# A change to a kernel

A Trainium2 kernel in raw Bass. Each change is traced through the code before it is run; then its result is given, and at the end why.

## The inputs

From the reference program:

~~~python
D_MODEL = 1024
BATCH = 1
SEQ = 1024
DEPTH = 2
GRID_W = 64
CTX_LEN = 256
HEAD_DIM = 64
ROPE_THETA = 10000.0
NORM_EPS = 1e-6
Q_BLOCK = 128
MIX_WIDTH = D_MODEL
A_HEADS = (MIX_WIDTH // 2) // (2 * HEAD_DIM)
A_QK = A_HEADS * 2 * HEAD_DIM
A_VDIM = 2 * HEAD_DIM
A_WIDTH = A_HEADS * A_VDIM
B_HEADS = (MIX_WIDTH // 2) // HEAD_DIM
B_WIDTH = B_HEADS * HEAD_DIM
NA_ROWS = 8
NA_COLS = 16
EVEN_IN = 2 * A_QK + A_WIDTH + 3 * B_WIDTH
C_HEADS = (MIX_WIDTH // 2) // HEAD_DIM
C_KV_HEADS = 2
C_REP = C_HEADS // C_KV_HEADS
C_Q = C_HEADS * HEAD_DIM
C_KV = C_KV_HEADS * HEAD_DIM
WINDOW = 128
D_HEADDIM = 64
D_INNER = MIX_WIDTH // 2
D_HEADS = D_INNER // D_HEADDIM
D_GROUPS = 2
D_HPG = D_HEADS // D_GROUPS
D_STATE = 128
D_CONV = 5
D_XBC = D_INNER + 2 * D_GROUPS * D_STATE
SSD_CHUNK = 128
ODD_IN = C_Q + 2 * C_KV + D_XBC + D_INNER + 2 * D_HEADS
N_EXPERTS = 16
EXPERT_FF = D_MODEL
CAPACITY_FACTOR = 2
~~~

The reference program's inputs, by name, type and shape:

~~~text
x: float32 [1, 1024, 1024]
c: float32 [1, 1024]
ctx: float32 [1, 256, 1024]
c_ctx: float32 [1024]
l0_w_mod: float32 [1024, 6144]
l0_b_mod: float32 [6144]
l0_g_pre_mix: float32 [1024]
l0_g_post_mix: float32 [1024]
l0_g_pre_ffn: float32 [1024]
l0_g_post_ffn: float32 [1024]
l0_w_in: float32 [1024, 3072]
l0_w_out: float32 [1024, 1024]
l0_lam_q1: float32 [64]
l0_lam_k1: float32 [64]
l0_lam_q2: float32 [64]
l0_lam_k2: float32 [64]
l0_subln_g: float32 [128]
l0_rpb: float32 [8, 15, 31]
l0_w_router: float32 [1024, 16]
l0_w_gate: float32 [16, 1024, 1024]
l0_w_up: float32 [16, 1024, 1024]
l0_w_down: float32 [16, 1024, 1024]
l1_w_mod: float32 [1024, 6144]
l1_b_mod: float32 [6144]
l1_g_pre_mix: float32 [1024]
l1_g_post_mix: float32 [1024]
l1_g_pre_ffn: float32 [1024]
l1_g_post_ffn: float32 [1024]
l1_w_in: float32 [1024, 2320]
l1_w_out: float32 [1024, 1024]
l1_sinks: float32 [8]
l1_conv_w: float32 [5, 1, 1024]
l1_conv_b: float32 [1024]
l1_a_log_f: float32 [8]
l1_a_log_b: float32 [8]
l1_dt_bias_f: float32 [8]
l1_dt_bias_b: float32 [8]
l1_d_skip: float32 [8]
l1_gnorm_g: float32 [512]
l1_w_router: float32 [1024, 16]
l1_w_gate: float32 [16, 1024, 1024]
l1_w_up: float32 [16, 1024, 1024]
l1_w_down: float32 [16, 1024, 1024]
~~~

## The kernel

This version passes the check below. Parts that the changes do not touch are left out, as marked.

~~~python
from contextlib import ExitStack
import math
import concourse.bass as bass
from concourse import mybir
F32 = mybir.dt.float32
I32 = mybir.dt.int32
U32 = mybir.dt.uint32
ALU = mybir.AluOpType
ACT = mybir.ActivationFunctionType
AX = mybir.AxisListType
P = 128
BANK = 512
D = 1024
KD = D // P
SEQ, CTX = 1024, 256
NTX, NTC = SEQ // P, CTX // P
NT = NTX + NTC
ROWS = SEQ + CTX
# ... lines 19 to 23 left out
START = 1
# ... lines 25 to 83 left out
        self.eng, self.sem, self.before, self.base, self.n = eng, sem, 0, 0, 0
# ... lines 85 to 89 left out
        self.before, self.n, self.per = self.before + self.n, 0, per
# ... lines 91 to 109 left out
class FirstLoads(Ahead):
    SLOTS = 4
# ... lines 112 to 128 left out
        sp = nc.sync
# ... lines 130 to 138 left out
class RestOfModulation:
    SLOTS = 4
# ... lines 141 to 154 left out
    def load(self, eng, n):
        a, k = divmod(n, KD)
        if n >= self.slots:
            eng.wait_ge(self.multiplied, START + n - self.slots + 1)
        eng.dma_start(self.places[n % self.slots], self.rest[a][0][k * P:(k + 1) * P, :]).then_inc(self.w_in[n % self.slots], 16)
# ... lines 160 to 183 left out
    def store(self, sp):
        for a in range(len(self.rest)):
            self.store_third(sp, a)
class DownAhead(Ahead):
# ... lines 188 to 194 left out
    def load(self, eng):
        for n, place in enumerate(self.places):
            eng.dma_start(place, self.thirds[0][0][n * P:(n + 1) * P, :]).then_inc(self.w_in[n], 16)
# ... lines 198 to 247 left out
def project(nc, K, begun, following, res, mod, w_in, proj, window_bias):
    ROUNDS = w_in.shape[1] // BANK
    SLOTS, ORDER, PAIRS = FirstLoads.SLOTS, FirstLoads.ORDER, FirstLoads.HALF
# ... lines 251 to 255 left out
    with Stage(nc, "proj0") as st:
# ... lines 257 to 259 left out
        shift, gain = st.sb("shift", [P, 2, KD]), st.sb("gain", [P, 2, KD])
        hT = begun.shared[:, 0:KD * ROWS].rearrange("p (k n) -> p k n", n=ROWS)
# ... lines 262 to 266 left out
        tp = [[st.ps(f"tp{s}{h}", [P, 4, P]) for h in range(2)] for s in range(2)]
        X = [st.ps(f"x{s}", [P, BANK]) for s in range(2)]
        Z, W = st.ps("z", [P, BANK]), st.ps("w", [P, BANK])
        T = tp[0]
# ... lines 271 to 288 left out
        with nc.Block() as block:
# ... lines 290 to 313 left out
            def _(pool):
# ... lines 315 to 319 left out
                for first, source in ((0, begun.sources[0]), (SEQ, begun.sources[1])):
                    pool.dma_start(res[first:first + source.shape[0], :], source).then_inc(copied, 16)
# ... lines 322 to 326 left out
            def _(act):
                def evacuate(i):
                    cond = ORDER[i] // NTX
                    act.wait_ge(tp_done, START + i + 1)
                    for k in range(HALF, KD):
                        a = nc.scalar.activation(hT[:, k, ORDER[i] * P:(ORDER[i] + 1) * P], tp[i % 2][1][:, k - HALF, :], ACT.Identity,
                                                 bias=shift[:, cond, k:k + 1], scale=gain[:, cond, k:k + 1])
                    a.then_inc(ha_done, 1)
                def normed(i):
                    s = i % SLOTS
                    act.wait_ge(xt_in[s], START + 16 * (i // SLOTS + 1))
                    nc.scalar.activation(sq[:], xt[:, s], ACT.Square, scale=D ** -0.5, accum_out=ms[:, i:i + 1]).then_inc(ms_done, 1)
                    act.wait_ge(ms_done, START + i + 1)
                    if i >= 3:
                        evacuate(i - 1)
                    act.wait_ge(rstd_done, START + i + 1)
                    if i >= 2:
                        act.wait_ge(tp_done, START + i - 1)
                    nc.scalar.activation(xn[:, i % 2], xt[:, s], ACT.Copy, scale=ms[:, i:i + 1]).then_inc(xn_done, 1)
# ... lines 346 to 365 left out
                normed(0)
                normed(1)
                act.wait_ge(vec_done, START + 4)
                evacuate(0)
                evacuate(1)
                normed(2)
                for b in range(PAIRS):
                    if b == 0:
                        keep(b)
                    if 2 * b + 3 < NT:
                        normed(2 * b + 3)
                    if b:
                        keep(b)
                    if 2 * b + 4 < NT:
                        normed(2 * b + 4)
                    elif 2 * b + 4 == NT:
                        evacuate(NT - 1)
# ... lines 383 to 391 left out
            def _(pe):
                def turn(i):
# ... lines 394 to 397 left out
                    for k in range(KD):
                        mm = nc.tensor.transpose(tp[i % 2][k // 4][:, k % 4, :], xn[:, i % 2, k * P:(k + 1) * P], K.ident[:])
                    mm.then_inc(tp_done, 1)
                def step(b, n):
# ... lines 402 to 404 left out
                    if n == 0:
# ... lines 406 to 411 left out
                        to, by, at = x, [hT[:, k, a] for k in range(HALF)], [w[:, s, k, left] for k in range(HALF)]
# ... lines 413 to 430 left out
                    elif n == 4:
                        pe.wait_ge(act_out, START + 4 * b + 3)
                        to, by, at = x, [hT[:, k, c] for k in range(HALF)], [w[:, s, k, right] for k in range(HALF)]
                    elif n == 5:
                        after(pe, dve_out, 3 * b)
                        to, by, at = W, [hT[:, HALF + k, a] for k in range(HALF)], [w[:, s, HALF + k, left] for k in range(HALF)]
                    else:
# ... lines 438 to 440 left out
                        to, by, at = x, [hT[:, HALF + k, c] for k in range(HALF)], [cols[:, s, 2, k, :] for k in range(HALF)]
# ... lines 442 to 477 left out
            def _(dve):
# ... lines 479 to 490 left out
                def row_sums(p):
                    a, c, to = tokens(p, 0), tokens(p, 1), slice(p * P, (p + 1) * P)
                    a11, a12, a21, a22 = hT[:, upper, a], hT[:, lower, a], hT[:, upper, c], hT[:, lower, c]
# ... lines 494 to 500 left out
                def turned(i):
                    t, cond = ORDER[i], ORDER[i] // NTX
                    dve.wait_ge(tp_done, START + i + 1)
                    for k in range(HALF):
                        v = nc.vector.tensor_scalar(hT[:, k, t * P:(t + 1) * P], tp[i % 2][0][:, k, :], gain[:, cond, k:k + 1],
# ... lines 506 to 534 left out
                for j in range(2):
# ... lines 536 to 538 left out
                    nc.vector.scalar_tensor_tensor(gain[:, :, at], high, 1.0, begun.g[:, at].unsqueeze(1).to_broadcast([P, 2, GROUPS]),
# ... lines 540 to 588 left out
def differential_attention(nc, K, first, following, proj, layer_idx, out, rest):
# ... lines 590 to 594 left out
    SLOTS = 3
# ... lines 596 to 611 left out
    with Stage(nc, "attn_a") as st:
# ... lines 613 to 630 left out
        S = [[st.ps(f"s{s}{m}", [P, BANK]) for m in range(2)] for s in range(2)]
# ... lines 632 to 642 left out
        with nc.Block() as block:
            @block.sync
            def _(sp):
# ... lines 646 to 654 left out
                later.load(sp, 0)
                load_qk(1)
                for n in range(1, later.slots):
                    later.load(sp, n)
# ... lines 659 to 667 left out
                later.store(sp)
# ... lines 669 to 691 left out
            def _(act):
# ... lines 693 to 726 left out
                for n in range(ITEMS):
# ... lines 728 to 741 left out
                    if n % 2:
                        for step in range(n - 1, n + 1):
                            if step + later.slots < later.steps:
                                later.load(act, step + later.slots)
# ... lines 746 to 886 left out
class WindowBias:
# ... lines 888 to 896 left out
    def spread(self, sp):
# ... lines 898 to 908 left out
        def load(h):
            if h >= 2:
                sp.wait_ge(self.win_out[h % 2], START + 48 * (h // 2))
            sp.dma_start(self.win[:, h % 2].rearrange("w (b c) -> w b c", c=GRID), skew[:, h * 15:(h + 1) * 15, 15:15 + GRID]).then_inc(self.win_in[h % 2], 16)
        load(0)
        for h in range(8):
            if h < 7:
                load(h + 1)
# ... lines 917 to 986 left out
class MixAhead(Ahead):
# ... lines 988 to 997 left out
    def load_rows(self, sp):
        first = self.from_rows[0] * P
        for slot, t in enumerate((0, NTX // 2)):
            sp.dma_start(self.ot[:, slot, :], self.mixed[t * P:(t + 1) * P, first:first + KD // 2 * P]).then_inc(self.w_in, 16)
# ... lines 1002 to 1011 left out
def local_attention(nc, K, kind, proj, sinks=None, first=None, following=None):
# ... lines 1013 to 1019 left out
    SLOTS = 4
# ... lines 1021 to 1068 left out
    with Stage(nc, "attn_" + kind) as st:
# ... lines 1070 to 1084 left out
        S = [[st.ps(f"s{s}{m}", [P, BANK]) for m in range(2)] for s in range(2)]
# ... lines 1086 to 1103 left out
        with nc.Block() as block:
            @block.sync
            def _(sp):
# ... lines 1107 to 1142 left out
                for i in range(PAIRS):
# ... lines 1144 to 1148 left out
                    if i == 1:
# ... lines 1150 to 1156 left out
                        following.load_rows(sp)
# ... lines 1158 to 1406 left out
def mix_out(nc, name, K, first, tiles, mixed, mod, g_post, g_pre, res, normed, moe, listed, down=None):
# ... lines 1408 to 1414 left out
    with Stage(nc, name) as st:
# ... lines 1416 to 1430 left out
        hT = st.sb("hT", [P, KD, P])
# ... lines 1432 to 1436 left out
        gain = st.sb("gain", [P, 2, KD])
# ... lines 1438 to 1450 left out
        (wr_in, late_in, vec_in, vec_done, to_done, o_out, mm_done, act_out, dve_out, cols_done, sums_done, ms1, rs1, r_done, x_done, ms2, rs2, xn_done, tx_done, hv, ha,
         strips_done, strips_out, l_done, mx_done, ex_done, aff_done, at_done, af_done, filled, zeros_in, dve_step, pool_step) = (st.sem(n) for n in (
             "wr_in late_in vec_in vec_done to_done o_out mm_done act_out dve_out cols_done sums_done ms1 rs1 r_done x_done ms2 rs2 xn_done tx_done hv ha "
             "strips_done strips_out l_done mx_done ex_done aff_done at_done af_done filled zeros_in dve_step pool_step").split())
        o_in, x_in, x_out, n_out = ([st.sem(f"{n}{s}") for s in range(2)] for n in ("o_in", "x_in", "x_out", "n_out"))
# ... lines 1456 to 1467 left out
        with nc.Block() as block:
            @block.sync
            def _(sp):
                def load(n):
                    slot, at = n % 2, tokens(n)
                    if n >= 2:
                        sp.wait_ge(to_done, START + n - 1)
                    sp.dma_start(ot[:, slot, :], mixed[at, ROWS0:ROWS0 + HALF * P]).then_inc(o_in[slot], 16)
                def load_residual(n):
                    slot, at = n % 2, tokens(n)
                    if n >= 2:
                        sp.wait_ge(xn_done, START + n - 1)
                        sp.wait_ge(x_out[slot], START + 16 * (n // 2))
                    sp.dma_start(xr[:, slot, :], res[at, :]).then_inc(x_in[slot], 16)
                for k in w_late:
                    first.load_chunk(sp, k, w[k], late_in)
                for c in range(conds):
                    sp.dma_start(gate[:, c, :], row(mod[c, 2 * D:3 * D], D)).then_inc(vec_in, 16)
                    sp.dma_start(shift[:, c, :], columns(mod[c, 3 * D:4 * D])).then_inc(vec_in, 16)
                    sp.dma_start(gain[:, c, :], columns(mod[c, 4 * D:5 * D])).then_inc(vec_in, 16)
# ... lines 1488 to 1492 left out
                load(2)
                load(3)
                for n in range(2, tiles):
                    load_residual(n)
                    if n + 2 < tiles:
                        load(n + 2)
# ... lines 1499 to 1502 left out
                    if n == 3 and down:
                        down.load(sp)
# ... lines 1505 to 1521 left out
            def _(act):
# ... lines 1523 to 1539 left out
                def square_x(n):
                    act.wait_ge(x_done, START + n + 1)
                    nc.scalar.activation(sq[:], xr[:, n % 2, :], ACT.Square, scale=D ** -0.5, accum_out=ms[:, n % 2, 1:2]).then_inc(ms2, 1)
                def scaled(n):
# ... lines 1544 to 1549 left out
                    act.dma_start(res[at, :], xr[:, slot, :]).then_inc(x_out[slot], 16)
                    act.dma_start(normed[at, :], xn[:, slot, :]).then_inc(n_out[slot], 16)
                def turned_normed(n):
# ... lines 1553 to 1556 left out
                    for k in range(4, KD):
                        a = nc.scalar.activation(hT[:, k, :], TX[1][:, k - 4, :], ACT.Identity, bias=shift[:, cond, k:k + 1],
                                                 scale=gain[:, cond, k:k + 1])
# ... lines 1560 to 1567 left out
                for p in range(PAIRS):
                    a, c = 2 * p - 2, 2 * p - 1
                    if p:
# ... lines 1571 to 1573 left out
                        square_x(c)
# ... lines 1575 to 1586 left out
                    square_x(a + 2)
# ... lines 1588 to 1595 left out
                square_x(c)
# ... lines 1597 to 1603 left out
                for slot in range(2):
                    for stored in (x_out, n_out):
                        act.wait_ge(stored[slot], START + 16 * tiles // 2)
            @block.vector
            def _(dve):
# ... lines 1609 to 1645 left out
                def gated(n):
# ... lines 1647 to 1650 left out
                    if n >= 1:
                        dve.wait_ge(x_done, START + n)
                    nc.vector.tensor_tensor(tmp[:], y[:, n % 4], gate[:, cond_of(n), :], ALU.mult).then_inc(r_done, 1)
                def summed(n):
# ... lines 1655 to 1657 left out
                    dve.wait_ge(x_in[slot], START + 16 * (n // 2 + 1))
                    nc.vector.scalar_tensor_tensor(xr[:, slot, :], tmp[:], rs[:, slot, 0:1], xr[:, slot, :], ALU.mult, ALU.add).then_inc(x_done, 1)
                def turned_normed(n):
                    cond = cond_of(n)
                    dve.wait_ge(tx_done, START + n + 1)
                    for k in range(4):
                        v = nc.vector.tensor_scalar(hT[:, k, :], TX[0][:, k, :], gain[:, cond, k:k + 1], shift[:, cond, k:k + 1],
# ... lines 1665 to 1693 left out
                for c in range(conds):
                    nc.vector.scalar_tensor_tensor(gain[:, c, :], gain[:, c, :], 1.0, g[:], ALU.add, ALU.mult).then_inc(vec_done, 1)
# ... lines 1696 to 1740 left out
            def _(pe):
# ... lines 1742 to 1805 left out
                def logits(n):
# ... lines 1807 to 1811 left out
                    for k in range(KD):
                        mm = nc.tensor.matmul(TX[1][strip_of(k % STRIPS), 0, :], wr[:, k, :], hT[:, k, :], start=(k < STRIPS), stop=(k >= KD - STRIPS))
# ... lines 1814 to 1888 left out
            self.both = st.sb("both", [P, 2, E])
# ... lines 1890 to 1896 left out
        self.bank = bank[:].rearrange("p a b -> p (a b)")[:, 0:4 * self.lanes].rearrange("p (a n) -> p a n", a=4)
# ... lines 1898 to 1920 left out
        t, bank = self.t, self.bank
# ... lines 1922 to 1952 left out
class FrontAhead(Ahead):
    SLOTS = 3
    def __init__(self, nc, K, res, mod, last_mod, g_post, g_pre, w_in, conv_w, conv_b, a_logs, dt_biases):
        super().__init__(nc, K, "front_ahead", side="right")
        self.res, self.mod, self.last_mod, self.g_post, self.g_pre, self.conv_w, self.conv_b = res, mod, last_mod, g_post, g_pre, conv_w, conv_b
# ... lines 1958 to 1961 left out
        self.shift, self.gain, self.g = self.sb("shift", [P, 2, KD]), self.sb("gain", [P, 2, KD]), self.sb("g", [P, KD])
# ... lines 1963 to 1969 left out
    def load(self, sp):
        for r in range(2):
            sp.dma_start(self.gate[:, r, :], row(self.last_mod[r, 5 * D:6 * D], D)).then_inc(self.gate_in, 16)
        sp.dma_start(self.gpost[:], row(self.g_post, D)).then_inc(self.gate_in, 16)
        for t in range(self.SLOTS):
            sp.dma_start(self.xt[:, t], self.res[t * P:(t + 1) * P, :]).then_inc(self.xt_in[t], 16)
        for r in range(2):
            sp.dma_start(self.shift[:, r, :], columns(self.mod[r, 0:D])).then_inc(self.vec_in, 16)
            sp.dma_start(self.gain[:, r, :], columns(self.mod[r, D:2 * D])).then_inc(self.vec_in, 16)
        sp.dma_start(self.g[:], columns(self.g_pre)).then_inc(self.vec_in, 16)
        sp.dma_start(self.wk[:, :, 0:KV], self.w_rows[:, :, KV0:KV0 + KV]).then_inc(self.wk_in, 16)
        sp.dma_start(self.wk[:, :, KV:], self.w_rows[:, :, DT0:DT0 + 2 * HEADS_D]).then_inc(self.wk_in, 16)
        for d in range(2):
            sp.dma_start(self.alog[:, d * HEADS_D:(d + 1) * HEADS_D], row(self.a_logs[d], HEADS_D)).then_inc(self.rate_in, 16)
            sp.dma_start(self.dtb[:, d * HEADS_D:(d + 1) * HEADS_D], row(self.dt_biases[d], HEADS_D)).then_inc(self.rate_in, 16)
        for d in range(TAPS):
            sp.dma_start(self.cw[:, d, :], columns(self.conv_w[d, 0])).then_inc(self.cw_in, 16)
        sp.dma_start(self.cw[:, TAPS, :], columns(self.conv_b)).then_inc(self.cw_in, 16)
# ... lines 1988 to 1990 left out
class FinishAhead(Ahead):
    def __init__(self, nc, K, res, mod, g_post):
        super().__init__(nc, K, "finish_ahead", side="right")
        self.res, self.mod, self.g_post = res, mod, g_post
        self.gate, self.gpost = self.sb("gate", [P, D]), self.sb("gpost", [P, D])
        self.vec_in = self.sem("vec_in")
    def load(self, sp):
        sp.dma_start(self.gate[:], row(self.mod[0, 5 * D:6 * D], D)).then_inc(self.vec_in, 16)
        sp.dma_start(self.gpost[:], row(self.g_post, D)).then_inc(self.vec_in, 16)
def experts(nc, name, K, listed, normed, mod, g_pre, w_gate, w_up, w_down, moe, following, down, last_third):
    N = CAPX + CAPC
    HALF = 4
    with Stage(nc, name) as st:
# ... lines 2004 to 2019 left out
        gain = st.sb("gain", [P, 2, KD])
        GU = [st.ps(f"gu{s}", [P, 2, 256]) for s in range(2)]
        TP = [st.ps(f"tp{h}", [P, 4, P]) for h in range(2)]
# ... lines 2023 to 2057 left out
        with nc.Block() as block:
            @block.sync
            def _(sp):
# ... lines 2061 to 2070 left out
                for c in range(conds):
                    sp.dma_start(shift[:, c, :], columns(mod[c, 3 * D:4 * D])).then_inc(vec_in, 16)
                    sp.dma_start(gain[:, c, :], columns(mod[c, 4 * D:5 * D])).then_inc(vec_in, 16)
                sp.dma_start(g[:], columns(g_pre)).then_inc(vec_in, 16)
                for n in range(opening.slots, opening.steps):
                    opening.load(sp, n)
# ... lines 2077 to 2082 left out
                following.load(sp)
# ... lines 2084 to 2089 left out
                for h in range(2):
                    sp.wait_ge(gu_done, START + E * KD + HALF * (h + 1))
                    for n in range(h * HALF, (h + 1) * HALF):
                        closing.load(sp, n)
# ... lines 2094 to 2096 left out
            def _(pool):
                link = Link(pool, pool_step)
                def gather(e):
# ... lines 2100 to 2104 left out
                    pool.indirect_dma_start(xg[:], None, normed, bass.IndirectOffsetOnAxis(ap=ixg[:, 0:1], axis=0)).then_inc(g_done, 16)
                    pool.indirect_dma_start(xc[:], None, normed, bass.IndirectOffsetOnAxis(ap=ixgc[:, 0:1], axis=0)).then_inc(g_done, 16)
# ... lines 2107 to 2138 left out
            def _(act):
                def transposed(e):
                    act.wait_ge(tp_done, START + e + 1)
                    for k in range(4, KD):
                        a = nc.scalar.activation(xT[:, k, 0:CAPX], TP[1][:, k - 4, :], ACT.Identity, bias=shift[:, 0, k:k + 1],
                                                 scale=gain[:, 0, k:k + 1])
# ... lines 2145 to 2171 left out
                closing.store(act)
            @block.vector
            def _(dve):
                link = Link(dve, dve_step)
                def transposed(e):
                    dve.wait_ge(tp_done, START + e + 1)
                    for k in range(4):
                        v = nc.vector.tensor_scalar(xT[:, k, 0:CAPX], TP[0][:, k, :], gain[:, 0, k:k + 1], shift[:, 0, k:k + 1],
# ... lines 2180 to 2182 left out
                    link(nc.vector.tensor_tensor(to, TC[:], gain[:, 1, :].unsqueeze(2).to_broadcast([P, KD, CAPC]), ALU.mult))
# ... lines 2184 to 2191 left out
                for c in range(conds):
                    nc.vector.scalar_tensor_tensor(gain[:, c, :], gain[:, c, :], 1.0, g[:], ALU.add, ALU.mult).then_inc(vec_done, 1)
# ... lines 2194 to 2340 left out
def last_experts(nc, name, K, listed, normed, mod, g_pre, w_gate, w_up, w_down, moe, following, out):
# ... lines 2342 to 2344 left out
    with Stage(nc, name) as st:
# ... lines 2346 to 2349 left out
        hT = st.sb("hT", [P, KD, P])
# ... lines 2351 to 2362 left out
        gain = st.sb("gain", [P, KD])
        ms = st.sb("ms", [P, NTX])
        last_ms = st.sb("last_ms", [P, 2])
        TP = [st.ps(f"tp{h}", [P, 4, P]) for h in range(2)]
# ... lines 2367 to 2375 left out
        (gate_done, ms_done, rs_done, m_done, x_done, stored, row_done, row_ms, row_rs, row_gated, row_out) = (st.sem(n) for n in (
            "gate_done ms_done rs_done m_done x_done stored row_done row_ms row_rs row_gated row_out").split())
# ... lines 2378 to 2384 left out
        def x_of(t):
            return own_x[:, t, :] if t < OWN else w[GATE][:, t, :]
# ... lines 2387 to 2397 left out
        with nc.Block() as block:
            @block.sync
            def _(sp):
                def load(i, half, e):
                    rows = weights[i][bass.ds(e, 1), half * BANK:(half + 1) * BANK, :].rearrange("a (k p) n -> p (a k) n", p=P)
                    sp.dma_start(w[i][:, half * HALF:(half + 1) * HALF, :], rows).then_inc(w_in[i][half], 16)
                sp.dma_start(shift[:], columns(mod[0, 3 * D:4 * D])).then_inc(vec_in, 16)
                sp.dma_start(gain[:], columns(mod[0, 4 * D:5 * D])).then_inc(vec_in, 16)
                sp.dma_start(g[:], columns(g_pre)).then_inc(vec_in, 16)
                for i in range(3):
                    for half in range(2):
                        load(i, half, 0)
                following.load(sp)
                with sp.Fori(0, E - 1) as e:
                    for i in (GATE, UP):
                        sp.wait_ge(mm_done, multiplied(e, i, 7))
                        load(i, 0, e + 1)
                        sp.wait_ge(mm_done, multiplied(e, i, 4))
                        load(i, 1, e + 1)
                    for half in range(2):
                        sp.wait_ge(y_done, START + e * 2 + (half + 1))
                        load(DOWN, half, e + 1)
                def load_rows(t):
                    sp.dma_start(x_of(t), following.res[t * P:(t + 1) * P, :]).then_inc(tile_in[t], 16)
                def load_sum(t):
                    sp.dma_start(m_of(t), moe[t * P:(t + 1) * P, :]).then_inc(tile_in[t], 16)
                for t in range(OWN):
                    load_rows(t)
                sp.wait_ge(mm_done, multiplied(E - 1, GATE, 4))
                sp.wait_ge(s_done, (E - 1) * 16)
                for t in range(NTX):
                    load_sum(t)
                    if t >= OWN:
                        load_rows(t)
                for t in range(NTX):
                    sp.wait_ge(x_done, START + t + 1)
                    sp.dma_start(out[t * P:(t + 1) * P, :], x_of(t)).then_inc(stored, 16)
                sp.wait_ge(stored, START + 16 * NTX)
            @block.gpsimd
            def _(pool):
                link = Link(pool, pool_step)
                def gather(e):
# ... lines 2440 to 2443 left out
                    pool.indirect_dma_start(xg[:], None, normed, bass.IndirectOffsetOnAxis(ap=ixg[:, 0:1], axis=0)).then_inc(g_done, 16)
# ... lines 2445 to 2462 left out
                pool.indirect_dma_start(xg[:], None, following.res, bass.IndirectOffsetOnAxis(ap=ixs[:, 0:1], axis=0)).then_inc(rows_in, 16)
# ... lines 2464 to 2478 left out
            def _(act):
                def transposed(e):
                    act.wait_ge(tp_done, START + e + 1)
                    for k in range(KD):
                        a = nc.scalar.activation(xT[:, k, :], TP[k // 4][:, k % 4, :], ACT.Identity, bias=shift[:, k:k + 1], scale=gain[:, k:k + 1])
# ... lines 2484 to 2493 left out
                def gates_and_up(e, last=False):
# ... lines 2495 to 2503 left out
                    for c in range(2):
                        act.wait_ge(ht_done, START + e * 2 + (c + 1))
                        for h in range(2):
                            to = hT[:, h * HALF:(h + 1) * HALF, c * HD:(c + 1) * HD].rearrange("p (j i) t -> p i j t", j=2)
# ... lines 2508 to 2531 left out
            def _(dve):
# ... lines 2533 to 2588 left out
                def summed(t):
                    dve.wait_ge(m_done, START + t + 1)
                    dve.wait_ge(rs_done, START + t + 1)
                    nc.vector.scalar_tensor_tensor(x_of(t), m_of(t), ms[:, t:t + 1], x_of(t), ALU.mult, ALU.add).then_inc(x_done, 1)
# ... lines 2593 to 2596 left out
                nc.vector.scalar_tensor_tensor(gain[:], gain[:], 1.0, g[:], ALU.add, ALU.mult).then_inc(vec_done, 1)
# ... lines 2598 to 2637 left out
            def _(pe):
# ... lines 2639 to 2685 left out
                def down_rows(e, k, h):
                    if h == 0:
                        pe.wait_ge(w_in[DOWN][k // HALF], START + e * 16 + 16)
                    return nc.tensor.matmul(Y[h][:], hT[:, k, :], w[DOWN][:, k, h * BANK:(h + 1) * BANK], start=(k == 0), stop=(k == KD - 1))
# ... lines 2690 to 2706 left out
                            mm.then_inc(y_done, 1)
                for i in (GATE, UP):
                    for p in PRODUCTS:
                        multiply(E - 1, i, p)
                for c in range(2):
                    turn_hidden(E - 1, c)
                pe.wait_ge(hid_out, START + E * 4)
                pe.wait_ge(dve_out, quarter_at(E - 1, UP, 3))
                for h in range(2):
                    for k in range(KD):
                        mm = down_rows(E - 1, k, h)
                    mm.then_inc(y_done, 1)
HEADS_D, GROUPS_D = 8, 2
INNER = HEADS_D * HD
XBC0, Z0, DT0 = 768, 1792, 2304
XLEN, CLEN, PAD, TAPS = SEQ + 4, CTX + 4, 2, 5
CONV_N = XLEN + CLEN - 2 * PAD
KV, KV0 = 256, 512
SCAN_STEPS = 2 * NT
LAST_PARTS = ((0, BANK - PAD), (BANK - PAD, SEQ), (SEQ, CONV_N))
def conv_column(t):
    return t * P if t < NTX else XLEN + (t - NTX) * P
class Kept:
    def __init__(self, nc, stack):
        def sb(name, shape):
            return stack.enter_context(nc.sbuf_tensor(f"kept_{name}", shape, F32))
        self.hT = sb("hT", [P, KD, ROWS])
        self.bc = sb("bc", [P, 2 * GROUPS_D, CONV_N])
        self.xb = sb("xb", [P, NT, INNER + GROUPS_D * P])
        self.dt = sb("dt", [P, NT, 2 * HEADS_D])
        self.ncum, self.wdt, self.ec, self.dec = (sb(v, [P, NT, 2 * HEADS_D]) for v in ("ncum", "wdt", "ec", "dec"))
        self.tri = sb("tri", [P, 2, P])
def front(nc, K, kept, first, res, proj, moe, sums):
    SLOTS = FrontAhead.SLOTS
    CHANNELS = KD
    PARTS = [(0, BANK, PAD), (BANK, BANK, PAD + BANK), (SEQ, CTX, XLEN + PAD)]
    TURNED = INNER // P + GROUPS_D
# ... lines 2744 to 2749 stand in the diff
        gate_in, vec_in, wk_in, cw_in, xt_in, w_sem = first.gate_in, first.vec_in, first.wk_in, first.cw_in, first.xt_in, first.w_sem
        mt = st.sb("mt", [P, SLOTS, D])
        early_m = kept.xb[:].rearrange("p a b -> p (a b)")[:, 0:EARLY_M * D].rearrange("p (s d) -> p s d", d=D)
        early_x = kept.bc[:].rearrange("p a b -> p (a b)")[:, 0:EARLY_X * D].rearrange("p (s d) -> p s d", d=D)
        mg = st.sb("mg", [P, 2, D])
        xn = st.sb("xn", [P, 2, D])
        ms = st.sb("ms", [P, NT])
        ms_moe = st.sb("ms_moe", [P, NT])
        ob = st.sb("ob", [P, 4, KV])
        dt, ncum, wdt, ec, dec, tri = kept.dt, kept.ncum, kept.wdt, kept.ec, kept.dec, kept.tri
        alog, dtb, rate_in, da = first.alog, first.dtb, first.rate_in, kept.ncum
        sp_a = st.sb("sp_a", [P, NT, 2 * HEADS_D])
        sp_b = st.sb("sp_b", [P, NT, 2 * HEADS_D])
        pad = st.sb("pad", [P, XLEN + CLEN])
        acc = st.sb("acc", [P, CONV_N])
        u_rows = gate[:].rearrange("p r n -> p (r n)")
        u, sums_row = u_rows[:, 0:CONV_N], u_rows[:, CONV_N:CONV_N + P]
        sq_moe, sq_x = acc[:, 0:D], gpost[:]
        tp = [[st.ps(f"tp{s}{h}", [P, 4, P]) for h in range(2)] for s in range(2)]
        pb = [st.ps(f"pb{s}", [P, BANK]) for s in range(4)]
        T = [tp[0][0], tp[0][1], tp[1][0]]
        sums_ps = tp[1][1][:].rearrange("p a b -> p (a b)")
        N2 = NT * 2 * HEADS_D
        cum_ps, tot_ps, row_ps = sums_ps[:, 0:N2], sums_ps[:, N2:2 * N2], sums_ps[:, 2 * N2:2 * N2 + P]
        rates_ready, sums_pe, lw_done, sums_act = (st.sem(n) for n in "rates_ready sums_pe lw_done sums_act".split())
        (gain_done, ms_done, rstd_done, xn_done, tp_done, hv_done, ha_done, gate_done, msm_done, rsm_done, m_done,
         x_done, kv_done, kv_out, zeroed, ch_done, padded, taps_done, u_done, tu_done, ut_out, sp1, sp2, pool_step, dve_step) = (
             st.sem(n) for n in (
                 "gain_done ms_done rstd_done xn_done tp_done hv_done ha_done gate_done msm_done rsm_done m_done "
                 "x_done kv_done kv_out zeroed ch_done padded taps_done u_done tu_done ut_out sp1 sp2 pool_step dve_step").split())
        m_in = [st.sem(f"m_in{t}") for t in range(NT)]
        AGAIN = NT - SLOTS - EARLY_X
        x_out, others_out = [st.sem(f"x_out{t}") for t in range(AGAIN)], st.sem("others_out")
        x_in = {t: st.sem(f"x_in{t}") for t in range(SLOTS, NT)}
        def m_of(t):
            return early_m[:, t, :] if t < EARLY_M else mt[:, t - EARLY_M, :]
        def x_of(t):
            return early_x[:, t - SLOTS, :] if SLOTS <= t < SLOTS + EARLY_X else xt[:, t % (SLOTS + EARLY_X), :]
        def wait_x(eng, t):
            eng.wait_ge(xt_in[t] if t < SLOTS else x_in[t], START + 16)
        stored = [st.sem(f"stored{s}") for s in range(4)]
# ... lines 2791 to 2809 stand in the diff
                for s in range(4):
                    sp.wait_ge(stored[s], START + 16 * len(range(s, NT + 1, 4)))
                st.renew(sp)
            @block.gpsimd
            def _(pool):
                link = Link(pool, pool_step)
                def rsqrt(at, done):
                    link(nc.gpsimd.tensor_tensor(at, at, K.eps[:, 0:1], ALU.add))
                    nc.gpsimd.tensor_tensor(at, at, K.neg_half[:, 0:1], ALU.pow).then_inc(done, 1)
                def rstd_of(t):
                    pool.wait_ge(ms_done, START + t + 1)
                    rsqrt(ms[:, t:t + 1], rstd_done)
                def root_of_moe(t):
                    pool.wait_ge(msm_done, START + t + 1)
                    rsqrt(ms_moe[:, t:t + 1], rsm_done)
                root_of_moe(0)
                root_of_moe(1)
                for t in range(NT):
                    rstd_of(t)
                    if t + 2 < NT:
                        root_of_moe(t + 2)
                    if t == 1:
                        link(nc.gpsimd.memset(pad[:], 0.0))
                        pool.sem_inc(zeroed, 1)
                link(nc.gpsimd.memset(tri[:], 1.0))
                link(nc.gpsimd.affine_select(out=tri[:, 0, :], in_=tri[:, 0, :], compare_op=ALU.is_ge, fill=0.0, base=0,
                                             pattern=[[1, P]], channel_multiplier=-1))
                link(nc.gpsimd.affine_select(out=tri[:, 1, :], in_=tri[:, 1, :], compare_op=ALU.is_ge, fill=0.0, base=0,
                                             pattern=[[-1, P]], channel_multiplier=1))
                pool.sem_inc(rates_ready, 1)
            @block.scalar
            def _(act):
                def square_moe(t):
                    act.wait_ge(m_in[t], START + 16)
                    after(act, msm_done, t)
# ... lines 2845 to 2857 stand in the diff
                    act.wait_ge(rstd_done, START + t + 1)
                    if t >= 2:
                        act.wait_ge(tp_done, START + t - 1)
                    nc.scalar.activation(xn[:, t % 2], x_of(t), ACT.Copy, scale=ms[:, t:t + 1]).then_inc(xn_done, 1)
# ... lines 2862 to 2870 stand in the diff
                    evacuate(t)
                    normed(t + 1)
                evacuate(NT - 1)
                act.wait_ge(sp1, START + 1)
                nc.scalar.activation(sp_a[:], sp_a[:], ACT.Exp, scale=-1.0).then_inc(sp2, 1)
                nc.scalar.activation(alog[:], alog[:], ACT.Exp).then_inc(sp2, 1)
                act.wait_ge(sp2, START + 2)
                nc.scalar.activation(sp_a[:], sp_a[:], ACT.Ln, bias=1.0).then_inc(sp2, 1)
                def fill_pad(c, part):
                    n = 3 * c + part
                    _, width, to = PARTS[part]
                    act.wait_ge(ch_done, START + n + 1)
                    if part == 0:
                        act.wait_ge(taps_done, START + c)
                    nc.scalar.activation(pad[:, to:to + width], pb[n % 4][:, 0:width], ACT.Copy).then_inc(padded, 1)
                def silu_parts(c):
                    for i, (first, end) in enumerate(LAST_PARTS):
                        act.wait_ge(taps_done, START + c + i + 1)
                        a = nc.scalar.activation(kept.bc[:, c - INNER // P, first:end], acc[:, first:end], ACT.Silu, bias=cw[:, TAPS, c:c + 1])
                    a.then_inc(u_done, 1)
                def silu(c):
                    if c == CHANNELS - 1:
                        return silu_parts(c)
                    act.wait_ge(taps_done, START + c + 1)
                    if 1 <= c < INNER // P:
                        act.wait_ge(tu_done, START + c)
                    to = u if c < INNER // P else kept.bc[:, c - INNER // P, :]
                    nc.scalar.activation(to, acc[:], ACT.Silu, bias=cw[:, TAPS, c:c + 1]).then_inc(u_done, 1)
                def turned(c):
                    act.wait_ge(tu_done, START + c + 1)
                    for r, tiles in enumerate(ROUNDS):
                        a = nc.scalar.activation(kept.xb[:, tiles[0]:tiles[-1] + 1, c * P:(c + 1) * P], T[r][:, 0:len(tiles), :], ACT.Copy)
                    a.then_inc(ut_out, 1)
                act.wait_ge(zeroed, START + 1)
                act.wait_ge(cw_in, START + 16 * (TAPS + 1))
                for t in range(AGAIN):
                    act.wait_ge(x_out[t], START + 16)
                act.wait_ge(others_out, START + 16 * (NT - AGAIN))
# ... lines 2909 to 2926 left out
            def _(pe):
                def turn(t):
# ... lines 2929 to 2932 left out
                    for k in range(KD):
                        mm = nc.tensor.transpose(tp[t % 2][k // 4][:, k % 4, :], xn[:, t % 2, k * P:(k + 1) * P], K.ident[:])
                    mm.then_inc(tp_done, 1)
                def keys_values(t):
# ... lines 2937 to 2940 left out
                    for k in range(KD):
                        mm = nc.tensor.matmul(pb[t % 4][:, 0:KV + 2 * HEADS_D], hT[:, k, t * P:(t + 1) * P], wk[:, k, :], start=(k == 0), stop=(k == KD - 1))
                    mm.then_inc(kv_done, 1)
                def channel(c, part):
# ... lines 2945 to 2953 left out
                    for k in range(KD):
                        mm = nc.tensor.matmul(pb[n % 4][:, 0:width], w[:, s, k, at:at + P], hT[:, k, first:first + width], start=(k == 0), stop=(k == KD - 1))
# ... lines 2956 to 2984 left out
                        turn_back(c - 1)
                    channel(c, 2)
                    if c == 0:
                        running_sums()
                    if c == 3:
                        pe.wait_ge(lw_done, START + 1)
                        nc.tensor.transpose(row_ps, ncum[:, 0:NTX, :].rearrange("p t r -> p (t r)"), K.ident[:]).then_inc(sums_pe, 1)
            @block.vector
            def _(dve):
                link = Link(dve, dve_step)
                dve.wait_ge(gate_in, START + 48)
                for r in range(2):
                    nc.vector.tensor_tensor(gate[:, r, :], gate[:, r, :], gpost[:], ALU.mult).then_inc(gate_done, 1)
                dve.wait_ge(gate_done, START + 2)
                def add_moe(t):
                    dve.wait_ge(m_in[t], START + 16)
                    if t >= 2:
                        dve.wait_ge(x_done, START + t - 1)
                    nc.vector.tensor_tensor(mg[:, t % 2], m_of(t), gate[:, t // NTX, :], ALU.mult).then_inc(m_done, 1)
                    dve.wait_ge(m_done, START + t + 1)
                    dve.wait_ge(rsm_done, START + t + 1)
                    wait_x(dve, t)
                    nc.vector.scalar_tensor_tensor(x_of(t), mg[:, t % 2], ms_moe[:, t:t + 1], x_of(t), ALU.mult, ALU.add).then_inc(x_done, 1)
                def out(t):
                    dve.wait_ge(kv_done, START + t + 1)
                    if t >= 4:
                        dve.wait_ge(stored[t % 4], START + 16 * (t // 4))
                    nc.vector.tensor_copy(ob[:, t % 4, :], pb[t % 4][:, 0:KV])
                    nc.vector.tensor_copy(kept.dt[:, t, :], pb[t % 4][:, KV:KV + 2 * HEADS_D]).then_inc(kv_out, 1)
                add_moe(0)
                dve.wait_ge(vec_in, START + 16 * 5)
                for r in range(2):
                    nc.vector.scalar_tensor_tensor(gain[:, r, :], gain[:, r, :], 1.0, g[:], ALU.add, ALU.mult).then_inc(gain_done, 1)
                dve.wait_ge(gain_done, START + 2)
                add_moe(1)
                for t in range(NT):
# ... lines 3021 to 3028 stand in the diff
                        out(t - 1)
                out(NT - 1)
                per_tile = lambda v: v.unsqueeze(1).to_broadcast([P, NT, 2 * HEADS_D])
                dve.wait_ge(rate_in, START + 16 * 4)
                dve.wait_ge(kv_out, START + NT)
                link(nc.vector.tensor_tensor(dt[:], dt[:], per_tile(dtb[:]), ALU.add))
                link(nc.vector.tensor_scalar(sp_b[:], dt[:], -1.0, None, ALU.mult))
                nc.vector.tensor_tensor(sp_a[:], dt[:], sp_b[:], ALU.max).then_inc(sp1, 1)
                dve.wait_ge(sp1, START + 1)
                link(nc.vector.tensor_scalar(sp_b[:], dt[:], 0.0, None, ALU.max))
                dve.wait_ge(sp2, START + 3)
                link(nc.vector.tensor_tensor(dt[:], sp_b[:], sp_a[:], ALU.add))
                link(nc.vector.tensor_scalar(alog[:], alog[:], -1.0, None, ALU.mult))
                link(nc.vector.tensor_tensor(da[:], dt[:], per_tile(alog[:]), ALU.mult))
                dve.sem_inc(rates_ready, 1)
                dve.wait_ge(cw_in, START + 16 * (TAPS + 1))
                for c in range(CHANNELS - 1):
                    if c == 1:
                        dve.wait_ge(sums_pe, START + 1)
                        flat = lambda v: v[:].rearrange("p t r -> p (t r)")
                        link(nc.vector.tensor_scalar(flat(ncum), cum_ps, -1.0, None, ALU.mult))
                        link(nc.vector.tensor_copy(flat(dec), tot_ps))
                        link(nc.vector.tensor_tensor(wdt[:], dec[:], ncum[:], ALU.add))
                        dve.sem_inc(lw_done, 1)
                    if c == 4:
                        dve.wait_ge(sums_act, START + 1)
                        link(nc.vector.tensor_tensor(wdt[:], wdt[:], dt[:], ALU.mult))
                    dve.wait_ge(padded, START + 3 * (c + 1))
                    after(dve, u_done, c)
                    link(nc.vector.tensor_scalar(acc[:], pad[:, 0:CONV_N], cw[:, 0, c:c + 1], None, ALU.mult))
                    for d in range(1, TAPS):
                        link(nc.vector.scalar_tensor_tensor(acc[:], pad[:, d:d + CONV_N], cw[:, d, c:c + 1], acc[:], ALU.mult, ALU.add))
                    dve.sem_inc(taps_done, 1)
                c = CHANNELS - 1
                after(dve, u_done, c)
                for i, (first, end) in enumerate(LAST_PARTS):
# ... lines 3065 to 3070 left out
def scan(nc, K, kept, sums, w_in, proj, d_skip, gnorm_g, rope, out, following):
# ... lines 3072 to 3096 left out
    with Stage(nc, "scan") as st:
# ... lines 3098 to 3148 left out
        with nc.Block() as block:
            @block.sync
            def _(sp):
# ... lines 3152 to 3176 left out
                def store(j):
                    t = order[j]
                    sp.wait_ge(o_done, START + j + 1)
                    sp.dma_start(out[t * P:(t + 1) * P, INNER:2 * INNER], o[:, j % 2, :]).then_inc(o_out[j % 2], 16)
                stored = 0
                for i in range(2, len(whole_steps)):
# ... lines 3183 to 3186 left out
                    if whole_steps[i - 2] - 3 in ends and i + 1 < len(whole_steps):
                        store(stored)
# ... lines 3189 to 3192 left out
                for j in range(stored, NTX):
                    store(j)
# ... lines 3195 to 3278 left out
            def _(dve):
# ... lines 3280 to 3337 left out
                def normed(j):
                    t = order[j]
                    dve.wait_ge(rs_done, START + j + 1)
                    if j == 0:
                        dve.wait_ge(const_in, START + 16 * 2)
                    if j >= 2:
                        dve.wait_ge(o_out[j % 2], START + 16 * (j // 2))
                    for g in range(GROUPS_D):
                        part = slice(g * GW, (g + 1) * GW)
                        v = nc.vector.scalar_tensor_tensor(o[:, j % 2, part], total[:, t, part], ms[:, t, g:g + 1], gn[:, part], ALU.mult, ALU.mult)
                    v.then_inc(o_done, 1)
                done = 0
                weights(0)
                for n in range(STEPS):
# ... lines 3352 to 3361 left out
                    if n - 3 in ends:
                        normed(done)
                        done += 1
                for j in range(done, NTX):
                    normed(j)
            @block.tensor
            def _(pe):
# ... lines 3369 to 3403 left out
                def fill(f, part):
# ... lines 3405 to 3411 left out
                    for k in range(part * KD // 2, (part + 1) * KD // 2):
                        mm = nc.tensor.matmul(F[f % 2][:], kept.hT[:, k, t * P:(t + 1) * P], w[:, int(kind == "q"), k, :], start=(k == 0), stop=(k == KD - 1))
# ... lines 3414 to 3428 left out
def trunk(nc, t, out):
    def dram(name, shape, dt=F32):
        return nc.dram_tensor(name, shape, dt, kind="Internal").ap()
    res = dram("res", (ROWS, D))
    normed = dram("normed", (ROWS, D))
# ... lines 3434 to 3440 left out
    with ExitStack() as stack, nc.allow_non_contiguous_dma(reason="vectors are spread over the partitions, and weights read in column blocks"):
# ... lines 3442 to 3444 left out
        for n in range(2):
# ... lines 3446 to 3448 left out
            if n == 0:
                lam = [layer[f"lam_{v}"] for v in ("q1", "k1", "q2", "k2")]
                with FirstLoads(nc, K, (t["x"][0], t["ctx"][0]), t["c"], t["c_ctx"], first, layer["w_in"], layer["g_pre_mix"]) as proj_ahead:
                    attn_ahead = AttentionAhead(nc, K, projs[n], rope, layer["subln_g"], lam)
                    project(nc, K, proj_ahead, attn_ahead, res, mods[n], layer["w_in"], projs[n], (layer["rpb"], skewed, lines))
# ... lines 3454 to 3459 left out
            else:
                with ExitStack() as shared:
                    kept = Kept(nc, shared)
                    with following:
                        front(nc, K, kept, following, res, projs[n], moe, sums)
# ... lines 3465 to 3468 left out
            with ExitStack() as over:
                down = over.enter_context(DownAhead(nc, K, [rest[2], rest[4]])) if with_ctx else None
                listed = over.enter_context(Listed(nc, K, n, with_ctx))
                with ExitStack() as aheads:
# ... lines 3473 to 3475 left out
                    mix_out(nc, f"mix{n}", K, mix_ahead, tiles, mixed, mods[n], layer["g_post_mix"], layer["g_pre_ffn"], res, normed, moe, listed, down)
                if n == 0:
                    following = FrontAhead(nc, K, res, mods[1], mods[0], layer["g_post_ffn"], *(t[f"l1_{v}"] for v in ("g_pre_mix", "w_in", "conv_w", "conv_b")),
                                           (t["l1_a_log_f"], t["l1_a_log_b"]), (t["l1_dt_bias_f"], t["l1_dt_bias_b"]))
                else:
                    following = FinishAhead(nc, K, res, mods[n], layer["g_post_ffn"])
                weights = layer["w_gate"], layer["w_up"], layer["w_down"]
                if with_ctx:
                    experts(nc, f"experts{n}", K, listed, normed, mods[n], layer["g_pre_ffn"], *weights, moe, following, down, rest[3])
                else:
                    last_experts(nc, f"experts{n}", K, listed, normed, mods[n], layer["g_pre_ffn"], *weights, moe, following, out[0])
# ... lines 3487 to 3510 left out
~~~

## The check

Each version is built for the chip and then run in the instruction-level simulator with its race detector on. The run must end, and the outputs must be finite and agree with the reference within bounds. A version can fail by a data race, a semaphore race, a deadlock, NaN or inf, wrong values, a read of memory that it has not written, or a refusal by the build. The simulator fills memory that was never written with NaN and refuses most reads of bytes that still belong to an earlier tile.

## Change 1, to the kernel above

~~~diff
--- before.py
+++ after.py
@@ -2744,6 +2744,7 @@
     ROUNDS = [list(range(0, 4)), list(range(4, 8)), list(range(8, NT))]
     hT = kept.hT
     EARLY_M, EARLY_X = 7, 5
+    ON_DVE = 5
     with Stage(nc, "front") as st:
         xt, g, shift, gain, gpost, gate, wk, w, cw = (
             first.xt, first.g, first.shift, first.gain, first.gpost, first.gate, first.wk, first.w, first.cw)
@@ -2791,19 +2792,31 @@
         with nc.Block() as block:
             @block.sync
             def _(sp):
-                def load(t):
+                def load_sum(t):
                     sp.dma_start(m_of(t), moe[t * P:(t + 1) * P, :]).then_inc(m_in[t], 16)
+                def load_rows(t):
                     if t >= SLOTS + EARLY_X:
                         sp.wait_ge(xn_done, START + t - SLOTS - EARLY_X + 1)
                         sp.wait_ge(x_out[t - SLOTS - EARLY_X], START + 16)
-                    if t >= SLOTS:
-                        sp.dma_start(x_of(t), res[t * P:(t + 1) * P, :]).then_inc(x_in[t], 16)
+                    sp.dma_start(x_of(t), res[t * P:(t + 1) * P, :]).then_inc(x_in[t], 16)
+                def store_rows(t):
+                    sp.wait_ge(x_done, START + t + 1)
+                    sp.dma_start(res[t * P:(t + 1) * P, :], x_of(t)).then_inc(x_out[t] if t < AGAIN else others_out, 16)
                 def store(t):
                     sp.wait_ge(kv_out, START + t + 1)
                     sp.dma_start(proj[t * P:(t + 1) * P, KV0:KV0 + KV], ob[:, t % 4, :]).then_inc(stored[t % 4], 16)
                 for t in range(NT):
-                    load(t)
+                    load_sum(t)
+                    if SLOTS <= t < SLOTS + EARLY_X:
+                        load_rows(t)
                 for t in range(NT):
+                    store_rows(t)
+                    if t == 3:
+                        for late in range(SLOTS + EARLY_X, NT):
+                            load_rows(late)
+                    if t >= 3:
+                        store(t - 3)
+                for t in range(NT - 3, NT):
                     store(t)
                 sp.wait_ge(sums_act, START + 2)
                 sp.dma_start(sums, sums_row).then_inc(stored[NT % 4], 16)
@@ -2845,13 +2858,12 @@
                     nc.scalar.activation(sq_moe, m_of(t), ACT.Square, scale=D ** -0.5, accum_out=ms_moe[:, t:t + 1]).then_inc(msm_done, 1)
                 def square_x(t):
                     act.wait_ge(x_done, START + t + 1)
-                    act.dma_start(res[t * P:(t + 1) * P, :], x_of(t)).then_inc(x_out[t] if t < AGAIN else others_out, 16)
                     after(act, ms_done, t)
                     nc.scalar.activation(sq_x, x_of(t), ACT.Square, scale=D ** -0.5, accum_out=ms[:, t:t + 1]).then_inc(ms_done, 1)
                 def evacuate(t):
                     act.wait_ge(tp_done, START + t + 1)
-                    for k in range(4, KD):
-                        a = nc.scalar.activation(hT[:, k, t * P:(t + 1) * P], tp[t % 2][1][:, k - 4, :], ACT.Identity,
+                    for k in range(ON_DVE, KD):
+                        a = nc.scalar.activation(hT[:, k, t * P:(t + 1) * P], tp[t % 2][k // 4][:, k % 4, :], ACT.Identity,
                                                  bias=shift[:, t // NTX, k:k + 1], scale=gain[:, t // NTX, k:k + 1])
                     a.then_inc(ha_done, 1)
                 def normed(t):
@@ -2862,9 +2874,13 @@
                 square_moe(0)
                 square_moe(1)
                 square_x(0)
+                square_moe(2)
                 normed(0)
+                square_x(1)
+                normed(1)
                 act.wait_ge(gain_done, START + 2)
-                for t in range(NT - 1):
+                evacuate(0)
+                for t in range(1, NT - 1):
                     if t + 2 < NT:
                         square_moe(t + 2)
                     square_x(t + 1)
@@ -3021,8 +3037,8 @@
                     if t + 2 < NT:
                         add_moe(t + 2)
                     dve.wait_ge(tp_done, START + t + 1)
-                    for k in range(4):
-                        v = nc.vector.tensor_scalar(hT[:, k, t * P:(t + 1) * P], tp[t % 2][0][:, k, :], gain[:, t // NTX, k:k + 1],
+                    for k in range(ON_DVE):
+                        v = nc.vector.tensor_scalar(hT[:, k, t * P:(t + 1) * P], tp[t % 2][k // 4][:, k % 4, :], gain[:, t // NTX, k:k + 1],
                                                     shift[:, t // NTX, k:k + 1], ALU.mult, ALU.add)
                     v.then_inc(hv_done, 1)
                     if t >= 1:
~~~

### Trace

**Step 1. The hunks in order.**
- H1: new constant `ON_DVE = 5`.
- H2 (SP): `load` becomes `load_sum` (`m_in`) and `load_rows` (`x_in`, `xn_done`, `x_out`). `store_rows` brings the `res` store to SP (`x_done`, `x_out`/`others_out`). `store` is interleaved.
- H3 (ACT): the `act.dma_start(res...)` goes. `evacuate` runs k = 5..7 with `tp[t % 2][k // 4][:, k % 4, :]`.
- H4 (ACT): `square_moe(2)`, `square_x(1)` and `normed(1)` move ahead of `gain_done` and `evacuate(0)`. The loop starts at 1.
- H5 (DVE): k runs 0..4 with the same `tp` indexing.

**Step 2. Constants and slots.** NT = 10, SLOTS = 3, EARLY_X = 5, so AGAIN = 10 - 3 - 5 = 2. Late row tiles are 8 and 9. `x_of(8)` is `xt[:, 0]` and `x_of(9)` is `xt[:, 1]`. Tiles 3..7 lie in `early_x`. `x_in` has keys 3..9. `load_rows` is called for 3..7 and for 8, 9, so every key exists. Tiles 0..2 come from `first.load`. `m_of` gives tiles 0..6 to `early_m` and 7..9 to `mt` slots 0..2, so no sum slot is reused.

**Step 3. Can SP lock against DVE through the late loads?** SP reaches `load_rows(8)` after `store_rows(3)`, which needs `x_done` START + 4. DVE runs `add_moe(0)`, `add_moe(1)`, then `add_moe(t + 2)` in trip t, so that value comes in trip 1. `load_rows(8)` needs `xn_done` START + 1 and `x_out[0]` START + 16. `load_rows(9)` needs `xn_done` START + 2 and `x_out[1]`. `normed(0)` and `normed(1)` supply the first, and `store_rows(0)` and `store_rows(1)` were issued already. DVE first needs `x_in[8]` in trip 6, and nothing up to `load_rows(8)` waits on trip 6. There is no cycle.

**Step 4. Can the interleaved `store` hold SP too long?** At SP t = 3, `store(0)` needs `kv_out` START + 1, from `out(0)` in trip 1. At t = 4, `x_done` START + 5 comes in trip 2, and `store(1)` needs `out(1)`, also trip 2. At t = 9, `x_done` START + 10 is trip 7 and `store(6)` needs `out(6)`, trip 7. In reverse, `out(4)` in trip 5 waits for `stored[0]` from SP t = 3. `out(8)` in trip 9 waits for START + 32, from `store(4)` at SP t = 7, whose inputs come in trip 5. The tail stores 7, 8 and 9. `stored[s]` totals are unchanged, and each `out` gets its release from an earlier trip.

**Step 5. Is the moved `res` store still ordered?** `sp.wait_ge(x_done, START + t + 1)` stands before it, and `x_done` is incremented by the `scalar_tensor_tensor` that writes `x_of(t)`. ACT only reads that tile beside the store. Slots 0 and 1 of `xt` are refilled after both `x_out[0]`/`x_out[1]` and the matching `xn_done`, and ACT's square precedes its `normed`. For `res`, load t precedes `wait_x`, `x_done` and then store t; different t are disjoint rows. Before `kept.bc` is overwritten ACT still waits for `x_out[t]` and `others_out` at START + 128, eight stores of 16. These are full counts, as the Trainium skill's DMA page requires. Nothing here races.

**Step 6. The ACT prologue against Pool and DVE.** The order is moe(0), moe(1), x(0), moe(2), `normed(0)`, x(1), `normed(1)`. Pool runs root(0), root(1), rstd(0), root(2), rstd(1). root(2) needs `msm_done` START + 3, given by moe(2), which precedes `normed(1)`. rstd(1) needs `ms_done` START + 2, given by x(1). x(1) needs `add_moe(1)`, which follows DVE's gain work and waits only on DMAs, root(1) and DVE itself. `normed(1)` writes `xn[:, 1]`, a fresh slot, and its skipped `tp_done` wait applies only from t = 2. `evacuate(0)` still follows `act.wait_ge(gain_done, START + 2)`. The loop's t = 1 does moe(3), x(2), `evacuate(1)`, `normed(2)`; its last trip, t = 8, does x(9), `evacuate(8)`, `normed(9)`. Each square and norm happens once.

**Step 7. Scratch of the squares.** `sq_x` is `gpost[:]`. The last DVE read of `gpost` precedes `add_moe(0)` through `dve.wait_ge(gate_done, START + 2)`, and x(0) waits for `x_done`. `sq_moe` is `acc`, chained by `after(act, msm_done, t)`. Moving moe(2) up changes neither.

**Step 8. Coverage and values of the evacuation.** DVE takes k = 0..4 and ACT k = 5..7, eight in all. For k = 4, `k // 4` is 1 and `k % 4` is 0, the place where `turn` wrote it. Both engines compute scale times input plus shift. DVE's operands are one PSUM tensor and two [P, 1] scalars in SBUF, with fp32 output in SBUF, so the form is legal. `hT` slices are disjoint, and `hv_done` is incremented by DVE's last instruction, k = 4. PE's waits at 2929 to 2932 and 2937 to 2940 are left out, so they cannot be confirmed.

**Step 9. Who shares a PSUM bank now?** Each `tp{s}{h}` is [P, 4, P] in fp32: 4 * 128 * 4 = 2048 bytes, exactly one bank. Before, DVE read only half 0 and ACT only half 1. Now DVE's k = 4 reads columns 0..127 of `tp[t % 2][1]`, while ACT's k = 5, 6, 7 read columns 128..511 of that same bank on all 128 partitions. Does anything order them? ACT's `evacuate(t)` has one wait, `act.wait_ge(tp_done, START + t + 1)`, and DVE has `dve.wait_ge(tp_done, START + t + 1)`. ACT does not wait for `hv_done`, and DVE does not wait for `ha_done` before k = 4. PE's reuse waits can only order later transposes after both, not the two readers with each other.

**Step 10. Could indirect waits separate them?** For t = 0, `add_moe(2)` needs moe(2), which ACT did before `normed(0)`, so it comes ahead of `tp_done`. It puts DVE after nothing in `evacuate(0)`. For t = 4, `add_moe(6)` needs root(6), hence moe(6). ACT issues that ahead of x(5) and `evacuate(4)`, so DVE's k = 4 follows moe(6) but not the evacuation. ACT's x(5) needs `add_moe(5)`, from DVE trip 3, before DVE's evacuation of tile 4. At t = 9 ACT's `evacuate(9)` and DVE's trip 9 both start from `tp_done` START + 10. No chain exists in any trip.

**Step 11. Does a read against a read matter?** The Trainium skill's PSUM page says that two different engines on one bank and quadrant collide even when both only read, at disjoint columns too; readers mostly get wrong data. The bytes are disjoint, so only a bank-level check reports it, and the stated check counts a PSUM bank conflict as a data race. Actual overlap depends on timing: DVE has four operations on half 0 ahead of k = 4, while ACT starts on half 1 at once with three. With 128 columns each, the two spans are of similar length, and the start offsets vary.

**Step 12. Weighing.** SP order, slots, prologue and semaphore totals closed. The open fault is the unordered ACT and DVE access to `tp[t % 2][1]`, present from tile 0 through tile 9. The expected first failure is a PSUM bank conflict; the remaining doubt is whether two reads at disjoint columns are reported.

Verdict before the run: it fails with a data race (chance of passing: 30 in 100).

### Result

The version failed with a data race.

~~~text
PsumBankConflict: PSUM bank conflict (core 0): Activation READ(front_tp01_ps) and the earlier DVE READ(front_tp01_ps) both use PSUM bank 1, partitions 0-31, and nothing orders them: the earlier instruction is DVE instruction #1620 and engine Activation is only synchronized with DVE instructions through #1613.
Prior Instruction I-13216 : DVE TensorScalarPtr out=[dt.float32@kept_hT_set+5120:[[10240, 128], [1, 128]]] in=[dt.float32@front_tp01_ps_set:[[512, 128], [1, 128]], dt.float32@front_ahead_gain_set+4:[[16, 128], [1, 1]], dt.float32@front_ahead_shift_set+4:[[16, 128], [1, 1]]] op0=AluOpType.mult reverse0=False op1=AluOpType.add reverse1=False apply_transpose=False is_tensor_scalar_addr=False is_scalar_tensor_tensor=False is_tensor_tensor_scan=False negate_second_output=False  update:S[signal34]++1
Current Instruction I-12448 : ACT Activation wait:S[signal33]>=2 out=[dt.float32@kept_hT_set+6400:[[10240, 128], [1, 128]]] in=[dt.float32@front_tp01_ps_set+128:[[512, 128], [1, 128]], dt.float32@front_ahead_shift_set+5:[[16, 128], [1, 1]], dt.float32@front_ahead_gain_set+5:[[16, 128], [1, 1]], 0] func=ActivationFunctionType.Identity 
~~~

## Trying a fix

Step 9 found this. DVE's `+5120` read is tile 0's k = 4; Activation's `+6400` read is k = 5, both in `front_tp01`, bank 1. Its `signal33` >= 2 wait is only `tp_done`. DVE must wait for `ha_done` before k = 4, leaving half 0 free to overlap.

~~~diff
--- before.py
+++ after.py
@@ -3039,4 +3039,6 @@
                     dve.wait_ge(tp_done, START + t + 1)
                     for k in range(ON_DVE):
+                        if k == 4:
+                            dve.wait_ge(ha_done, START + t + 1)
                         v = nc.vector.tensor_scalar(hT[:, k, t * P:(t + 1) * P], tp[t % 2][k // 4][:, k % 4, :], gain[:, t // NTX, k:k + 1],
                                                     shift[:, t // NTX, k:k + 1], ALU.mult, ALU.add)
~~~

Each `ha_done` increment follows ACT's k = 7, so DVE's k = 4 follows all three ACT reads. `evacuate(t)` needs `add_moe(t + 1)` and earlier work, already issued by DVE, so no cycle appears. The reverse order, DVE's k = 4 before ACT's next use of the bank, likely comes through PE's left-out reuse wait on `hv_done`. That and the first run's early stop leave some doubt. Chance of passing: 87 in 100.

The patched version passed the check.

The pass confirms that waiting for `ha_done` ahead of k = 4 closes the bank conflict without a deadlock; the patched version was not run on a chip. The patch cures the fault and keeps `ON_DVE = 5`. It gives up the overlap of DVE's k = 4 with ACT's three reads of the same tile, and DVE's work after k = 4 stands behind the same wait. The forecast's reverse order rested on a guess at PE's left-out waits; the pass raised no conflict there.

## Why change 1 failed

The deciding rule is on the Trainium skill's PSUM page: two engines may not access one bank × quadrant together, reads against reads and disjoint columns included. Before the change, `range(4)` and `range(4, KD)` kept DVE in half 0 and ACT in half 1. On a chip, an actual overlap would raise `PSUM_COLLISION` and mostly give wrong reads, by that page; whether these two reads overlap in time was not run.

The trace in hindsight. Step 9 decided it, and what it says of the two readers holds. Step 10 rightly found no indirect order, and step 11 supplied the read-against-read rule. Step 11 overstates one thing: the text of the check does not name PSUM bank conflicts, and only the result shows that one counts as a data race. Step 8 left PE's waits open because they are not printed, and step 9's remark on PE's reuse waits rests on those same lines. The remark on span lengths in step 11 is an estimate, not run. The patched version keeps the new SP order and the ACT prologue, so the simulator accepts both.

To carry over. When a change moves the split of PSUM evacuation between DVE and ACT, compute the bank of every moved slice and look for a wait, or a chain of waits, that orders the two engines wherever they share a bank and quadrant, even if both only read disjoint columns.
